# A change to a kernel

A Trainium2 kernel in raw Bass for eight cores. Each change is traced through the code before it is run; then its result is given, and at the end why.

## The inputs

From the reference program:

~~~python
D_MODEL = 1024
BATCH = 4
SEQ = 4096
DEPTH = 1
N_Q_HEADS = 16
N_KV_HEADS = 4
HEAD_DIM = 64
Q_WIDTH = N_Q_HEADS * HEAD_DIM
KV_WIDTH = N_KV_HEADS * HEAD_DIM
WINDOW = 128
BLOCK = 128
GMLP_WIDTH = 1024
GMLP_GROUPS = 8
GMLP_GROUP_DIM = GMLP_WIDTH // GMLP_GROUPS
CHUNK = 128
D_FF = 4 * D_MODEL
LN_EPS = 1e-5
DEEPNORM_ALPHA = (2 * DEPTH) ** 0.25
DEEPNORM_BETA = (8 * DEPTH) ** -0.25
IN_SPLITS = (Q_WIDTH, KV_WIDTH, KV_WIDTH, 2 * GMLP_WIDTH, D_MODEL, D_MODEL)
IN_WIDTH = sum(IN_SPLITS)
kernel_name = "hybrid_swa_gmlp_gated_deepnorm"
def setup_inputs(seed: int = 0) -> dict:
    key = jax.random.key(seed)
    ks = jax.random.split(key, 18)
    f32 = jnp.float32
    L = DEPTH
    def nrm(k, shape, s):
        return jax.random.normal(k, shape, f32) * s
    return {
        "x": jax.random.normal(ks[0], (BATCH, SEQ, D_MODEL), f32),
        "w_in": nrm(ks[1], (L, D_MODEL, IN_WIDTH), D_MODEL ** -0.5),
        "b_in": nrm(ks[2], (L, IN_WIDTH), 0.02),
        "attn_sinks": nrm(ks[3], (L, N_Q_HEADS), 0.5),
        "gmlp_ln_g": 1.0 + nrm(ks[4], (L, GMLP_WIDTH), 0.05),
        "gmlp_ln_b": nrm(ks[5], (L, GMLP_WIDTH), 0.02),
        "gmlp_w_s": nrm(ks[6], (L, GMLP_GROUPS, CHUNK, CHUNK), CHUNK ** -0.5),
        "gmlp_b_s": 1.0 + nrm(ks[7], (L, GMLP_GROUPS, CHUNK), 0.1),
        "w_branch_attn": nrm(ks[8], (L, Q_WIDTH, D_MODEL), Q_WIDTH ** -0.5),
        "w_branch_gmlp": nrm(ks[9], (L, GMLP_WIDTH, D_MODEL), GMLP_WIDTH ** -0.5),
        "w_out": nrm(ks[10], (L, D_MODEL, D_MODEL), DEEPNORM_BETA * D_MODEL ** -0.5),
        "ln1_g": 1.0 + nrm(ks[11], (L, D_MODEL), 0.05),
        "ln1_b": nrm(ks[12], (L, D_MODEL), 0.02),
        "w_up": nrm(ks[13], (L, D_MODEL, D_FF), D_MODEL ** -0.5),
        "w_down": nrm(ks[14], (L, D_FF, D_MODEL), DEEPNORM_BETA * D_FF ** -0.5),
        "ln2_g": 1.0 + nrm(ks[15], (L, D_MODEL), 0.05),
        "ln2_b": nrm(ks[16], (L, D_MODEL), 0.02),
    }
~~~

## The kernel

This version passes the check below. Parts that the changes do not touch are left out, as marked.

~~~python
import contextlib
import numpy as np
import concourse.bass as bass
import concourse.mybir as mybir
from concourse.bass_utils import run_bass_kernel_spmd
F32 = mybir.dt.float32
BF16 = mybir.dt.bfloat16
AF = mybir.ActivationFunctionType
ALU = mybir.AluOpType
AX = mybir.AxisListType
D = 1024
SEQ = 4096
# ... lines 13 to 15 left out
NB = 8
G = NB * 128
# ... lines 18 to 23 left out
NEG = -1.0e30
class Buf:
    __slots__ = ("name", "last_w", "readers")
    def __init__(self, name):
        self.name = name
        self.last_w = None
        self.readers = []
class Op:
    __slots__ = ("eng", "fn", "deps", "dma", "chan", "ndma", "signal", "ev_sem", "ev_val", "cost", "table", "alt", "lead")
    def __init__(self, eng, fn, dma, chan, ndma):
        self.eng = eng
        self.fn = fn
        self.deps = set()
# ... lines 37 to 42 left out
        self.cost = 0.2
# ... lines 44 to 47 left out
class Prog:
# ... lines 49 to 52 left out
    def op(self, eng, fn, reads=(), writes=(), dma=False, chan=None, ndma=1):
        o = Op(eng, fn, dma, chan, ndma)
        for b in reads:
            if b.last_w is not None:
                o.deps.add(b.last_w)
        for b in writes:
            if b.last_w is not None:
                o.deps.add(b.last_w)
            for r in b.readers:
                o.deps.add(r)
        for b in reads:
            b.readers.append(o)
        for b in writes:
            b.last_w = o
            b.readers = []
        o.deps.discard(o)
        if dma:
            if chan is None:
                chan = (list(writes) + list(reads))[0]
            o.chan = chan
        self.ops[eng].append(o)
        return o
    @staticmethod
    def alias_after(new_bufs, old_bufs):
        acc = []
        for b in old_bufs:
            if b.last_w is not None:
                acc.append(b.last_w)
            acc += b.readers
        for nb in new_bufs:
            nb.readers = nb.readers + acc
    def schedule(self):
# ... lines 85 to 92 left out
        while True:
# ... lines 94 to 120 left out
            _, at, e, pos, o, home = best
# ... lines 122 to 138 left out
    def build(self, final_waits=()):
        nc = self.nc
        self.schedule()
        for e in ENGS:
            for o in self.ops[e]:
                keep = set()
# ... lines 145 to 160 left out
        seen = set()
# ... lines 162 to 166 left out
        with contextlib.ExitStack() as st:
# ... lines 168 to 183 left out
            def run(eng_name, eng, tail=()):
                known = {}
                for o in prog.ops[eng_name]:
# ... lines 187 to 191 left out
                    for k, (s, v) in need.items():
                        if known.get(k, 0) >= v:
                            continue
                        eng.wait_ge(s, v)
# ... lines 196 to 204 left out
                for o in tail:
                    eng.wait_ge(o.ev_sem, o.ev_val)
            @block.tensor
            def _(eng):
                run("pe", eng)
            @block.scalar
            def _(eng):
                run("act", eng)
            @block.vector
            def _(eng):
                run("dve", eng)
            @block.gpsimd
            def _(eng):
                run("pool", eng)
            @block.sync
            def _(eng):
                run("sp", eng, tail=final_waits)
def build_program():
    nc = bass.Bass("TRN2", target_bir_lowering=False)
    def din(name, shape):
        return nc.dram_tensor(name, list(shape), F32, kind="ExternalInput").ap()
    NW = 33
    xt_d = din("xt", [2 * NG, 4, 128, 1024])
    wz_d = din("wz", [2, 4, 128, 1024])
    xh_d = din("xh", [128, 1024])
    wst_d = din("wst", [NW - 2, 128, 4096])
    x_d = din("x", [TOK, D])
    bcol_d = din("bcol", [128, 52])
# ... lines 233 to 244 stand in the diff
        def sb(name, shape, dt=F32):
            return st.enter_context(nc.sbuf_tensor(name, list(shape), dt))
        P = Prog(nc)
        xT = sb("xT_s", [128, 8 * (G + 128)], BF16)
        xp = {"h": xT[:, 0:1024].rearrange("p (k t) -> p k t", k=8),
              0: xT[:, 1024:5120].rearrange("p (k t) -> p k t", k=8), 1: xT[:, 5120:9216].rearrange("p (k t) -> p k t", k=8)}
        reg1 = sb("reg1", [128, 8192], F32)
        reg2 = sb("reg2", [128, 2, 8, 512], BF16)
        reg3 = sb("reg3", [128, 2, 8, 512], BF16)
        reg4 = sb("reg4", [128, 2, 8, 512], BF16)
        VW = 66
        KD = 4 * (G + 128)
        regK = sb("regK", [128, KD + (NB + 1) * 4 * VW], BF16)
        ring = [sb("ring%d" % i, [128, 4096], BF16) for i in range(NSLOT)]
        scr = sb("scr", [128, 12, 512], F32)
# ... lines 260 to 282 stand in the diff
        r1b = reg1[:].bitcast(BF16)
        uT = r1b[:, 8192:16384].rearrange("p (e t) -> p e t", e=8)
        vln = r1b[:, 0:8192].rearrange("p (b f) -> p b f", b=NB)
        mixb = reg1[:].rearrange("p (h e t) -> p h e t", h=2, e=8)
        x1 = reg1[:].rearrange("p (b f) -> p b f", b=NB)
# ... lines 288 to 294 stand in the diff
        Vaug = regK[:, KD:].rearrange("p (b h w) -> p b h w", b=NB + 1, h=4)
        rK32 = regK[:, 0:6144].bitcast(F32)
        xres = [rK32[:, i * 1024:(i + 1) * 1024] for i in range(3)]
        bzv = rK32[:, 0:1024]
        B_ps = [Buf("ps%d" % i) for i in range(8)]
        B_h = [Buf("h%d" % i) for i in range(12)]
        B_ring = [[Buf("ring%d" % i)] for i in range(NSLOT)]
        B_st = [Buf("st%d" % i) for i in range(NST)]
        B_amx = [Buf("amx%d" % i) for i in range(3)]
        B_bes = [Buf("bes%d" % i) for i in range(3)]
        B_den = [Buf("den%d" % i) for i in range(2)]
        B_ablk = [Buf("ablk%d" % i) for i in range(2)]
        B_ln = Buf("ln")
        B_keep = [Buf("kk"), Buf("kv")]
        C = {n: Buf(n) for n in ("bcol", "hgate", "brow", "ident", "sinks", "wsT", "tril", "Cg", "wsTb", "masks", "mhalf", "ones", "warm")}
# ... lines 310 to 336 left out
        def flat2(b):
            return ps[:, b:b + 2, :].rearrange("p b n -> p (b n)")
# ... lines 339 to 341 left out
        def timed(o, cost, table=None):
            o.cost = cost
            o.table = table
            return o
# ... lines 346 to 352 left out
        def tt(out, in0, in1, op, R, W, eng="dve"):
            return timed(P.op(eng, lambda e: e.tensor_tensor(out=out, in0=in0, in1=in1, op=op), reads=R, writes=W), dve_cost(out))
        def stt(out, in0, scalar, in1, op0, op1, R, W):
            return timed(P.op("dve", lambda e: e.scalar_tensor_tensor(out=out, in0=in0, scalar=scalar, in1=in1, op0=op0, op1=op1),
                              reads=R, writes=W), dve_cost(out))
# ... lines 358 to 362 left out
        def act(out, in_, func, R, W, bias=0.0, scale=1.0):
            tab = "gelu" if func == AF.Gelu_apprx_tanh else "exp" if func == AF.Exp else None
            return timed(P.op("act", lambda e: e.activation(out=out, in_=in_, func=func, bias=bias, scale=scale), reads=R, writes=W),
                         0.28 + width(out) / 1120.0, tab)
        def either(out, in_, R, W, bias=None):
            func, b_ = (AF.Copy, 0.0) if bias is None else (AF.Identity, bias)
            o = timed(P.op("act", lambda e: e.activation(out=out, in_=in_, func=func, bias=b_, scale=1.0), reads=R, writes=W),
                      0.28 + width(out) / 1120.0)
            if bias is None:
                o.alt = (lambda e: e.tensor_copy(out=out, in_=in_), 0.17 + width(out) / 1500.0)
            else:
                o.alt = (lambda e: e.tensor_scalar(out=out, in0=in_, scalar1=bias, scalar2=None, op0=ALU.add), dve_cost(out))
            return o
        def cp(out, in_, R, W):
            return timed(P.op("dve", lambda e: e.tensor_copy(out=out, in_=in_), reads=R, writes=W), 0.17 + width(out) / 1500.0)
        def ld(dst, src, W, after=()):
            o = timed(P.op("sp", lambda e: e.dma_start(out=dst, in_=src), writes=W, dma=True), width(dst) / 600.0)
            o.deps.update(after)
            return o
        def mm8(out, lhs, rhs, R, W):
            pairs = [(lhs(k), rhs(k)) for k in range(8)]
            def f(e):
                r = None
                for k, (a, b) in enumerate(pairs):
                    r = e.matmul(out, lhsT=a, rhs=b, start=(k == 0), stop=(k == 7))
                return r
# ... lines 389 to 428 left out
        B_x = {"h": [Buf("xh")], 0: [Buf("x0_%d" % i) for i in range(4)], 1: [Buf("x1")]}
        def load_x(g, part):
# ... lines 431 to 435 left out
            timed(P.op("pool", lambda e: e.dma_start(out=dst, in_=src),
                       writes=B_x[part], dma=True, chan=B_x[part][0]), 1.7 if part == "h" else 6.7)
        B_bzv = Buf("bzv")
        B_cst = Buf("cst")
        r3f = reg3[:].rearrange("p h e t -> p (h e t)").bitcast(F32)
        rs["where"][(0, "zv", 0)] = 0
        rs["where"][(0, "zv", 1)] = 1
        rs["free"] = rs["free"][2:]
        rs["next"] = 2
        B_ring[0] = [Buf("r0_%d" % i) for i in range(4)]
        B_ring[1] = [Buf("r1_%d" % i) for i in range(4)]
        B_x[1] = [Buf("x1_%d" % i) for i in range(4)]
# ... lines 448 to 462 stand in the diff
        def first(dst, src, kp, B):
            timed(P.op("pool", lambda e: e.dma_start(out=dst[:, kp * 1024:(kp + 1) * 1024], in_=src[kp]),
                       writes=[B[kp]], dma=True), 1.65)
        cp(xflat[0][:, 0:1024], stage[0][0], [stage[0][1]], [B_x[0][0]])
        act(ring[0][:, 0:512], stage[1][0][:, 0:512], AF.Copy, [stage[1][1]], [B_ring[0][0]])
        cp(ring[0][:, 512:1024], stage[1][0][:, 512:1024], [stage[1][1]], [B_r00])
        for kp in range(1, 4):
            first(xflat[0], xt_d[0], kp, B_x[0])
# ... lines 471 to 473 left out
        for kp in range(4):
            first(xflat[1], xt_d[1], kp, B_x[1])
        def keep_busy(n, after):
            def f(e):
                r = None
                for _ in range(n):
                    r = e.matmul(ps[:, 5, :], lhsT=zero[:, 0:128], rhs=zero[:, 128:640], start=True, stop=True)
                return r
            o = timed(P.op("pe", f, reads=[B_zero], writes=[B_ps[5]]), 0.22 * n)
            o.deps.update(after)
            return o
        def spread_bias(after):
# ... lines 486 to 497 stand in the diff
        B_tri, B_idf = Buf("tri"), Buf("idf")
        def load_consts(after):
            ld(t2, trilT_d[:, :], [B_tri], after)
# ... lines 501 to 509 stand in the diff
            tt(wsTb[:], t01.rearrange("p (g t) -> p g t", g=8), t2.unsqueeze(1).broadcast_to([128, 8, 128]), ALU.mult,
               [B_cst, B_tri], [C["wsTb"]])
            cp(identb[:], idf, [B_idf], [C["ident"]])
            P.op("dve", lambda e: e.memset(ones, 1.0), writes=[C["ones"]])
        def spatial_bias():
# ... lines 515 to 518 left out
            timed(P.op("pe", fC, reads=[C["ones"], C["wsTb"]], writes=[B_ps[b], B_ps[b + 1]]), 0.45)
            for gi in range(8):
                stt(Cg[:, gi, :], ps[:, b + gi // 4, (gi % 4) * 128:(gi % 4 + 1) * 128], bcol[:, 40 + gi:41 + gi], Cg[:, gi, :],
                    ALU.mult, ALU.add, [B_ps[b + gi // 4], C["bcol"], C["Cg"]], [C["Cg"]])
        def prepare_sinks():
            ts(negsink[:], sinks[:], -1.0, ALU.mult, [C["sinks"]], [C["sinks"]])
            P.op("dve", lambda e: e.tensor_reduce(out=negsk4[:], in_=negsink[:].rearrange("p (h j) -> p h j", h=4), axis=AX.X, op=ALU.min),
                 reads=[C["sinks"]], writes=[C["sinks"]])
        def load_ln(idx, after=()):
            ld(lnbuf[:], lnrep_d[:, 2 * idx:2 * idx + 2, :], [B_ln], after)
# ... lines 529 to 540 left out
        def pipeline(n, stages, skew, hook=None):
            for t in range(n + max(skew)):
                for fn, sk in zip(stages, skew):
                    if 0 <= t - sk < n:
                        fn(t - sk)
                if hook is not None:
                    hook(t)
        out_ops = []
        def group(g, prev, bzv_buf):
            B_bzv = bzv_buf
            B_vln = [Buf("vln%d" % b) for b in range(NB)]
            B_uT = [[Buf("uT") for _ in range(2)] for _ in range(8)]
            B_sg = [Buf("sg0"), Buf("sg1")]
            if prev is None:
                for b in range(NB):
                    Prog.alias_after([B_vln[b]] + B_uT[b], [b_ for _, b_ in stage])
            else:
                for b in range(NB):
                    Prog.alias_after([B_vln[b]], [prev["x1"][b // 2]])
                for e_ in range(8):
# ... lines 561 to 566 stand in the diff
            wz = [wz0, wz1]
            zc = [dict() for _ in range(NB)]
            def zv_evac(blk, b2):
                zt, bzt = h2(6 + 2 * rot("zt", 3))
                tt(zt, flat2(b2), bzv, ALU.add, [B_ps[b2], B_ps[b2 + 1], B_bzv], bzt)
                act(zt, zt, AF.Gelu_apprx_tanh, bzt, bzt)
                zc[blk] = (zt, bzt)
            def zv_A(blk):
                b2 = bank2()
                xb4, xs = xp[blk // 4], slice(blk % 4 * 128, blk % 4 * 128 + 128)
                mm8(ps[:, b2, :], lambda k: xb4[:, k, xs], lambda k: wz[0][:, k, :], bz0 + B_x[blk // 4], [B_ps[b2]])
                mm8(ps[:, b2 + 1, :], lambda k: xb4[:, k, xs], lambda k: wz[1][:, k, :], bz1 + B_x[blk // 4], [B_ps[b2 + 1]])
# ... lines 579 to 641 left out
            def zu(e_, th):
# ... lines 643 to 646 left out
                act(uT[:, e_, th * 512:(th + 1) * 512], ps[:, b, :], AF.Gelu_apprx_tanh, [B_ps[b], C["bcol"]], [B_uT[e_][th]],
                    bias=bcol[:, 8 + e_:9 + e_])
            set_banks([0, 1, 2, 3, 4, 5])
            def spatial(gi, th):
                b = sbank()
                def f(e):
                    r = None
                    for b4 in range(4):
                        r = e.matmul(ps[:, b, b4 * 128:(b4 + 1) * 128], lhsT=vln[:, th * 4 + b4, gi * 128:(gi + 1) * 128], rhs=wsTb[:, gi, :],
                                     start=True, stop=True)
                    return r
                timed(P.op("pe", f, reads=B_vln[th * 4:th * 4 + 4] + [C["wsTb"]], writes=[B_ps[b]]), 0.23)
                tq, btq = h1(rot("tq", 3))
                stt(tq.rearrange("p (a t) -> p a t", a=4), ps[:, b, :].rearrange("p (a t) -> p a t", a=4), bcol[:, 32 + gi:33 + gi],
                    Cg[:, gi, :].unsqueeze(1).broadcast_to([128, 4, 128]), ALU.mult, ALU.add, [B_ps[b], C["bcol"], C["Cg"]], btq)
                tt(sgT[:, th, gi, :], tq, uT[:, gi, th * 512:(th + 1) * 512], ALU.mult, btq + [B_uT[gi][th]], [B_sg[th]])
            for e_ in range(8):
# ... lines 664 to 666 left out
                        rest.pop(0)()
                if e_ % 4 == 3:
                    release((g, "zu", e_ // 4))
                if e_ >= 4:
                    for th in range(2):
# ... lines 672 to 677 stand in the diff
            for c_ in range(2):
                for ip, (part, t0, n) in enumerate((("h", 0, 128), (0, 128, 512), (1, 640, 512))):
                    if part == "h" and g > 0:
                        continue
                    b = bank()
                    mm8(ps[:, b, 0:n], lambda k: wkv[:, k, c_ * 128:(c_ + 1) * 128], lambda k: xp[part][:, k, :], bkv + B_x[part], [B_ps[b]])
                    for half in range(2):
                        hk = 2 * c_ + half
                        pr = slice(half * 64, half * 64 + 64)
                        po = slice(64 - half * 64, 128 - half * 64)
                        for i, pd in enumerate((pr, po)):
                            act(kdT[pd, hk, t0:t0 + n], ps[pr, b, 0:n], AF.Identity, [B_ps[b], C["bcol"]], [B_kd[hk][ip + 3 * i]], bias=bcol[pr, 48 + hk:49 + hk])
                if c_ == 0:
                    for e_ in (4, 5):
                        for th in range(2):
                            spatial(e_, th)
            P.op("pool", lambda e: e.memset(Vaug[:, :, :, 64:65], 1.0), writes=[B_V[NB + 1]])
            if g > 0:
# ... lines 696 to 701 stand in the diff
                        spatial(6 + b0 // 5, th)
                nb_ = 1 if b0 == 0 else 2
                b = bank()
                def fv(e, b0=b0, nb_=nb_, b=b):
                    r = None
                    for i in range(nb_):
                        src, c0 = (xp["h"], 0) if b0 == 0 else (xp[(b0 - 1) // 4], (b0 + i - 1) % 4 * 128)
                        for k in range(8):
                            r = e.matmul(ps[:, b, i * 256:(i + 1) * 256], lhsT=src[:, k, c0:c0 + 128], rhs=wkv[:, k, 256:512],
                                         start=(k == 0), stop=(k == 7))
# ... lines 712 to 721 stand in the diff
            B_q = [[Buf("q") for _ in range(2)] for _ in range(8)]
            B_at = [Buf("at0"), Buf("at1")]
            if prev is None:
                Prog.alias_after(B_ablk, [B_zero])
                Prog.alias_after(B_at, [B_cst, B_tri, B_idf, C["ones"]])
            else:
                for th in range(2):
                    Prog.alias_after([B_at[th]], prev["h"][0][th])
                    Prog.alias_after([b_[th] for b_ in B_q], prev["h"][1][th])
            B_mb = [[Buf("mb") for _ in range(2)] for _ in range(8)]
            for th in range(2):
                Prog.alias_after([m[th] for m in B_mb], B_vln if th == 0 else [b for u in B_uT for b in u])
            B_mT = [Buf("mT0"), Buf("mT1")]
            gate = {}
            def q_unit(e_, th):
                w, bw = w8((g, "q", e_ // 4))
# ... lines 738 to 744 stand in the diff
                mm8(ps[:, b, :], lambda k: w[:, k, (e_ % 2) * 128:(e_ % 2 + 1) * 128], lambda k: xp[th][:, k, :],
                    bw + B_x[th], [B_ps[b]])
                tg, btg = h1(9 + rot("tg", 3))
                c0 = (0 if kind == "ga" else 8) + e_
                act(tg, ps[:, b, :], AF.Tanh, [B_ps[b], C["hgate"]], btg, bias=hgate[:, c0:c0 + 1], scale=0.5)
                gate[kind, e_, th] = (tg, btg)
            def branch_unit(kind, e_, th):
                w, bw = w8p((g, kind, e_ // 2), 1)
                b = bank()
                src, bs_ = (sgT, B_sg[th]) if kind == "gb" else (attnT, B_at[th])
                mm8(ps[:, b, :], lambda k: w[:, k, (e_ % 2) * 128:(e_ % 2 + 1) * 128], lambda k: src[:, th, k, :], bw + [bs_], [B_ps[b]])
                tg, btg = gate.pop((kind, e_, th))
                if kind == "gb":
                    stt(mixb[:, th, e_, :], tg, 1.0, ps[:, b, :], ALU.add, ALU.mult, btg + [B_ps[b]], [B_mb[e_][th]])
# ... lines 759 to 770 left out
            for e_ in range(8):
# ... lines 772 to 774 left out
                if e_ % 2 == 1:
                    gbs[-1].append(rel((g, "gb", e_ // 2)))
            gas = []
            for e_ in range(8):
                gas.append([lambda e_=e_: gate_unit("ga", e_, 0)])
                gas.append([lambda e_=e_: branch_unit("ga", e_, 0)])
            for i, q_ in enumerate(qs):
                dense.append([q_] if i < 7 else [q_, rel((g, "q", 0)), rel((g, "q", 1))])
                dense.append(gbs.pop(0))
            dense += gbs
            set_banks([5, 6, 7])
            units = [(th, hk, b) for th in range(2) for hk in range(4) for b in range(4)]
            NU = len(units)
            cx = [dict() for _ in units]
            def att_S(t):
                th, hk, bb = units[t]
# ... lines 791 to 840 stand in the diff
                c = cx[t]
# ... lines 842 to 852 stand in the diff
                c = cx[t]
                ai = (t // 4) % 3
                di = t % 2
                d = den[:, di, :]
                Ov = c["Ov"]
                tt(d[:, 0:4], Ov[:, :, 64:65].rearrange("p j o -> p (j o)"), bes[:, ai, 16 + bb * 4:20 + bb * 4], ALU.add, [B_ps[4], B_bes[ai]], [B_den[di]])
                P.op("dve", lambda e: e.reciprocal(out=d[:, 4:8], in_=d[:, 0:4]), reads=[B_den[di]], writes=[B_den[di]])
                bi = (t // 4) % 2
                tt(ablk[:, bi, bb, :].rearrange("p (j d) -> p j d", j=4), Ov[:, :, 0:64], d[:, 4:8].unsqueeze(2).broadcast_to([128, 4, 64]), ALU.mult,
                   [B_ps[4], B_den[di]], [B_ablk[bi]])
            def att_A(t):
                th, hk, bb = units[t]
                if bb != 3:
# ... lines 866 to 880 stand in the diff
            per = len(dense + gas[:6]) / NT
            done = 0
            for t in range(NT):
                if 0 <= t - 4 < NU:
# ... lines 885 to 903 left out
                if t == NU:
                    for th in range(2):
                        Prog.alias_after([B_mT[th]], [b_[th] for b_ in B_q])
            todo = todo[done:]
            B_xr = [Buf("xr%d" % i) for i in range(3)]
            Prog.alias_after(B_xr, B_kv)
# ... lines 910 to 916 stand in the diff
            for blk in range(3):
                load_xres(blk)
            set_banks(list(range(8)))
            for it in todo:
                for f_ in it:
                    f_()
            Prog.alias_after(B_x1[0:4], [m[0] for m in B_mb])
            oc = [dict() for _ in range(NB)]
            def o_A(blk):
                th, bb = blk // 4, blk % 4
                b2 = bank2()
                for half in range(2):
                    w, bw = w8((g, "o", half))
                    mm8(ps[:, b2 + half, :], lambda k: mixT[:, th, k, bb * 128:(bb + 1) * 128], lambda k: w[:, k, :], bw + [B_mT[th]], [B_ps[b2 + half]])
# ... lines 931 to 946 left out
            def o_C(blk):
                th, bb = blk // 4, blk % 4
# ... lines 949 to 951 left out
                def f(e):
                    r = None
                    for e_ in range(8):
                        r = e.transpose(out=XT[:, e_, :], in_=xb[:, e_ * 128:(e_ + 1) * 128], identity=identb[:])
                    return r
# ... lines 957 to 1006 left out
            B_bzn = None
            if g + 1 < NG:
                B_bzn = Buf("bzv")
                Prog.alias_after([B_bzn], B_xr)
                ld(bzv, bzv_d[:, :], [B_bzn])
            def mlp(fh, ups):
# ... lines 1013 to 1025 left out
                def dmm(blk, b2, quarter, halves):
                    th, bb = blk // 4, blk % 4
                    def f(e):
                        r = None
                        for fi in range(quarter * 4, quarter * 4 + 4):
                            for half in halves:
                                r = e.matmul(ps[:, b2 + half, :], lhsT=hreg[fi // 8][:, th, fi % 8, bb * 128:(bb + 1) * 128],
                                             rhs=wd[quarter][:, fi % 4, half * 512:(half + 1) * 512], start=(fi == 0), stop=(fi == 15))
                        return r
# ... lines 1035 to 1037 left out
                def dcol(blk, bk, c0, n):
                    th, bb = blk // 4, blk % 4
                    def f(e):
                        r = None
                        for fi in range(16):
                            r = e.matmul(ps[:, bk, 0:n], lhsT=hreg[fi // 8][:, th, fi % 8, bb * 128:(bb + 1) * 128],
                                         rhs=wd[fi // 4][:, fi % 4, c0:c0 + n], start=(fi == 0), stop=(fi == 15))
                        return r
# ... lines 1046 to 1049 left out
                def d_A(blk):
# ... lines 1051 to 1058 left out
                    r2, br2 = h2(2 * rot("r2", 3))
# ... lines 1060 to 1077 left out
                    else:
# ... lines 1079 to 1082 left out
                        P.op("dve", lambda e: e.tensor_tensor_reduce(out=r2, in0=xb_, in1=flat2(b2), scale=1.0, scalar=0.0, op0=ALU.add, op1=ALU.add,
                                                                     accum_out=t[:, 0:1]),
# ... lines 1085 to 1093 left out
                    dc[blk] = (r2, br2, s)
                def d_C(blk):
                    r2, br2, s = dc[blk]
                    row0 = g * G + blk * 128
                    t = lst[:, s, :]
                    if g == NG - 1 and blk == NB - 1:
                        for half in range(2):
                            hs = slice(half * 512, (half + 1) * 512)
                            stt(r2[:, hs], r2[:, hs], t[:, 12:13], lnbuf[:, 0, hs], ALU.subtract, ALU.mult, [br2[half], B_st[s], B_ln], [br2[half]])
                        for half in range(2):
                            hs = slice(half * 512, (half + 1) * 512)
                            stt(r2[:, hs], r2[:, hs], t[:, 15:16], lnbuf[:, 1, hs], ALU.mult, ALU.add, [br2[half], B_st[s], B_ln], [br2[half]])
                            out_ops.append(P.op("sp", (lambda hs: lambda e: e.dma_start(out=y_d[row0:row0 + 128, hs], in_=r2[:, hs]))(hs),
                                                reads=[br2[half]], dma=True))
                    else:
# ... lines 1109 to 1116 stand in the diff
                if fh == 0:
                    for blk in range(NB):
                        d_A(blk)
                else:
                    for blk in range(NB):
                        d_A(blk)
                        d_C(blk)
                for i in range(4):
# ... lines 1125 to 1131 stand in the diff
            carry = group(g, carry, B_bzv)
        P.build(final_waits=out_ops)
    mybir.codegen_inst_isa_subclasses(nc)
    return nc
def _rep(v, n=128):
    return np.ascontiguousarray(np.broadcast_to(np.asarray(v, np.float32)[None], (n,) + tuple(np.shape(v))))
def kernel(x, w_in, b_in, attn_sinks, gmlp_ln_g, gmlp_ln_b, gmlp_w_s, gmlp_b_s,
           w_branch_attn, w_branch_gmlp, w_out, ln1_g, ln1_b, w_up, w_down, ln2_g, ln2_b):
    f = lambda a: np.ascontiguousarray(np.asarray(a, dtype=np.float32))
# ... lines 1141 to 1143 left out
    bq = b[0:1024].reshape(8, 128).T
    bzu = b[1536:2560].reshape(8, 128).T
    bga = b[3584:4608].reshape(8, 128).T
    bgg = b[4608:5632].reshape(8, 128).T
    gcol = f(gmlp_ln_g)[0].reshape(8, 128).T
    gbcol = f(gmlp_ln_b)[0].reshape(8, 128).T
    bk = b[1024:1280].reshape(4, 64).T
    bkd = np.concatenate([bk, bk], axis=0)
    bcol = f(np.concatenate([bq, bzu, bga, bgg, gcol, gbcol, bkd], axis=1))
# ... lines 1153 to 1167 stand in the diff
    w_up0, w_dn0, w_o0 = f(w_up)[0], f(w_down)[0], f(w_out)[0]
    wa0, wg0 = f(w_branch_attn)[0], f(w_branch_gmlp)[0]
    def pieces(a):
        return np.transpose(a.reshape(128, 4, 1024), (1, 0, 2))
    wz = f(np.stack([pieces(tile(w_in0, c, 512)) for c in (2560, 3072)]))
    slots = [tile(w_in0, c, 512) for c in (1536, 2048, 1024, 0, 512)]
    slots += [np.concatenate([tile(w_in0, 4608 + i * 256, 256), tile(wg0, i * 256, 256)], axis=1) for i in range(4)]
    slots += [np.concatenate([tile(w_in0, 3584 + i * 256, 256), tile(wa0, i * 256, 256)], axis=1) for i in range(4)]
# ... lines 1176 to 1179 left out
    wst = f(np.stack(slots))
    shared = {
        "wst": wst, "wz": wz, "bcol": bcol, "brow": brow, "bzv": bzv, "lnrep": lnrep, "sinks": sinks,
# ... lines 1183 to 1185 left out
    for c in range(NCORES):
        bi, half = c // 2, c % 2
# ... lines 1188 to 1204 left out
    for c in range(NCORES):
        bi, half = c // 2, c % 2
        out[bi, half * TOK:(half + 1) * TOK] = res.results[c]["y"]
    return out
~~~

## The check

Each version is built for the chip and then run in the instruction-level simulator with its race detector on. The run must end, and the outputs must be finite and agree with the reference within bounds. A version can fail by a data race, a semaphore race, a deadlock, NaN or inf, wrong values, a read of memory that it has not written, or a refusal by the build. The simulator fills memory that was never written with NaN and refuses most reads of bytes that still belong to an earlier tile.

## Change 1, to the kernel above

~~~diff
--- before.py
+++ after.py
@@ -233,12 +233,12 @@
     brow_d = din("brow", [128, 256])
     bzv_d = din("bzv", [128, 1024])
     lnrep_d = din("lnrep", [128, 4, 1024])
-    sinks_d = din("sinks", [128, 16])
+    sinks_d = din("sinks", [128, 8])
     wsT_d = din("wsT", [128, 8, 128])
     trilT_d = din("trilT", [128, 128])
     bs_d = din("bs", [128, 1024])
-    amask_d = din("amask", [128, 256])
-    amask0_d = din("amask0", [128, 256])
+    amask_d = din("amask", [128, 384])
+    amask0_d = din("amask0", [128, 384])
     ident_d = din("ident", [128, 128])
     y_d = nc.dram_tensor("y", [TOK, D], F32, kind="ExternalOutput").ap()
     with contextlib.ExitStack() as st:
@@ -260,23 +260,26 @@
         lnbuf = sb("lnbuf", [128, 2, 1024], F32)
         Cg = sb("Cg", [128, 8, 128], F32)
         wsTb = sb("wsTb", [128, 8, 128], BF16)
-        masks = sb("masks", [128, 2, 256], F32)
-        ablk = sb("ablk", [128, 2, 4, 256], BF16)
+        lnf = lnbuf[:].rearrange("p a n -> p (a n)")
+        ablk = lnf[:, 0:1024].bitcast(BF16).rearrange("p (a b n) -> p a b n", a=2, b=4)
+        masks = lnf[:, 1024:1792].rearrange("p (a n) -> p a n", a=2)
+        brow = lnf[:, 1792:2048]
+        VX = sb("VX", [128, 2, NB, 4, VW], BF16)
+        Vlo, Vhi = VX[:, 0], VX[:, 1]
         bcol = sb("bcol_s", [128, 52])
         hgate = sb("hgate", [128, 16])
-        brow = sb("brow_s", [128, 256])
-        keep = sb("keep", [128, 4 * 128 + 4 * 64], BF16)
+        keep = xT[:, 0:768]
         kpk, kpv = keep[:, 0:512].rearrange("p (h t) -> p h t", h=4), keep[:, 512:768].rearrange("p (h d) -> p h d", h=4)
         identb = sb("identb", [128, 128], BF16)
-        sinks = sb("sinks_s", [128, 16])
-        negsink = sb("negsink", [128, 16])
+        sinks = sb("sinks_s", [128, 8])
+        negsink = sb("negsink", [128, 8])
         negsk4 = sb("negsk4", [128, 4])
         mhalf = sb("mhalf", [128, 1])
         NST = 4
         lst = sb("lst", [128, NST, 16])
         fin = sb("fin", [128, 24])
         B_fin = Buf("fin")
-        amx = sb("amx", [128, 3, 8])
+        amx = sb("amx", [128, 3, 16])
         bes = sb("bes", [128, 3, 32])
         den = sb("den", [128, 2, 8])
         ps = st.enter_context(nc.psum_tensor("ps", [128, 8, 512], F32))
@@ -288,7 +291,7 @@
         sgT = reg2
         x1T = reg2
         attnT = reg3
-        qT = reg4
+        qT = reg4[:].rearrange("p h e t -> p h (e t)").rearrange("p h (k s c q) -> p h k s c q", k=4, s=8, c=2)
         mixT = reg4
         hreg = [reg3, reg4]
         kdT = regK[:, 0:KD].rearrange("p (h t) -> p h t", h=4)
@@ -448,15 +451,15 @@
         warm = sb("warm", [128, 2])
         P.op("dve", lambda e: e.memset(warm[:], 0.0), writes=[C["warm"]])
         act(warm[:, 1:2], warm[:, 0:1], AF.Gelu_apprx_tanh, [C["warm"]], [C["warm"]])
-        rowz, ones1 = lnbuf[0:1, 0, :], lnbuf[0:1, 1, 0:128]
-        P.op("dve", lambda e: e.memset(ones1, 1.0), writes=[B_ln])
-        zero = ablk[:].rearrange("p a b c -> p (a b c)")
+        rowz, ones1 = scr[0:1, 0:2, :].rearrange("p a n -> p (a n)"), scr[0:1, 2, 0:128]
+        P.op("dve", lambda e: e.memset(ones1, 1.0), writes=[B_h[2]])
+        zero = ablk.rearrange("p a b c -> p (a b c)")
         B_zero = Buf("zero")
         P.op("dve", lambda e: e.memset(zero[:, 0:640], 0.0), writes=[B_zero])
         stage = [(reg1[:, i * 1024:(i + 1) * 1024], Buf("stage%d" % i)) for i in range(2)]
         ld(stage[0][0], xt_d[0, 0], [stage[0][1]])
         ld(stage[1][0], wz_d[0, 0], [stage[1][1]])
-        ld(rowz, bzv_d[0:1, :], [B_ln])
+        ld(rowz, bzv_d[0:1, :], B_h[0:2])
         ld(bcol[:], bcol_d[:, :], [C["bcol"]])
         xflat = {th: xp[th].rearrange("p k t -> p (k t)") for th in range(2)}
         B_r00 = Buf("r0_0b")
@@ -486,12 +489,17 @@
             def f(e):
                 e.matmul(ps[:, 6, :], lhsT=ones1, rhs=rowz[:, 0:512], start=True, stop=True)
                 return e.matmul(ps[:, 7, :], lhsT=ones1, rhs=rowz[:, 512:1024], start=True, stop=True)
-            timed(P.op("pe", f, reads=[B_ln], writes=[B_ps[6], B_ps[7]]), 1.8).deps.add(after)
+            timed(P.op("pe", f, reads=B_h[0:3], writes=[B_ps[6], B_ps[7]]), 1.8).deps.add(after)
             cp(bzv, flat2(6), [B_ps[6], B_ps[7]], [B_bzv])
         keep_busy(24, [])
         ring_pump()
         load_x(0, "h")
         P.op("dve", lambda e: e.memset(mhalf[:], -0.5), writes=[C["mhalf"]])
+        B_vx = Buf("vx")
+        for half in range(2):
+            rows, rest_ = slice(half * 64, half * 64 + 64), slice(64 - half * 64, 128 - half * 64)
+            P.op("dve", (lambda half, r: lambda e: e.memset(VX[r, half], 0.0))(half, rest_), writes=[B_vx]).cost = 1.2
+            P.op("dve", (lambda half, r: lambda e: e.memset(VX[r, half, :, :, 64:65], 1.0))(half, rows), writes=[B_vx]).cost = 0.2
         ts(hgate[:], bcol[:, 16:32], 0.5, ALU.mult, [C["bcol"]], [C["hgate"]])
         t01, t2, idf = r3f[:, 0:1024], r3f[:, 1024:1152], r3f[:, 1152:1280]
         ones = r3f[:, 1280:1344].bitcast(BF16)
@@ -501,9 +509,11 @@
             ld(t01, wsT_d.rearrange("p g t -> p (g t)"), [B_cst], after)
             ld(idf, ident_d[:, :], [B_idf], after)
             ld(Cg[:].rearrange("p g t -> p (g t)"), bs_d[:, :], [C["Cg"]], after)
+        def load_masks(after=()):
+            ld(brow, brow_d[:, :], [C["brow"]], after)
+            ld(masks[:, 0, :], amask_d[:, :], [C["masks"]], after)
         def load_more_consts(after):
-            ld(brow[:], brow_d[:, :], [C["brow"]], after)
-            ld(masks[:, 0, :], amask_d[:, :], [C["masks"]], after)
+            load_masks(after)
             ld(sinks[:], sinks_d[:, :], [C["sinks"]], after)
             ld(masks[:, 1, :], amask0_d[:, :], [C["masks"]], after)
         def prepare_consts():
@@ -561,6 +571,8 @@
                     Prog.alias_after(B_uT[e_], [prev["x1"][4 + e_ // 2]])
                 Prog.alias_after(B_sg, prev["x1T"])
                 B_bzv = prev["bzv"]
+                Prog.alias_after(B_ablk + [C["masks"], C["brow"]], [B_ln])
+                load_masks()
             set_banks(list(range(8)))
             wz0, bz0 = w8((g, "zv", 0))
             wz1, bz1 = w8((g, "zv", 1))
@@ -672,6 +684,16 @@
                         spatial(e_ - 4, th)
             B_kd = [[Buf("kd") for _ in range(6)] for _ in range(4)]
             B_V = [Buf("V") for _ in range(NB + 2)]
+            B_vl, B_vh = [Buf("vl") for _ in range(NB)], [Buf("vh") for _ in range(NB)]
+            for b_ in B_vl + B_vh:
+                b_.last_w = B_vx.last_w if prev is None else None
+            if prev is not None:
+                Prog.alias_after(B_vl + B_vh, prev["vx"])
+            def split_v(b0, n):
+                lo, hi = max(b0, 1), min(b0 + n, NB)
+                if b0 + n > lo:
+                    either(Vlo[0:64, lo - 1:b0 + n - 1, :, 0:64], Vaug[0:64, lo:b0 + n, :, 0:64], B_V[lo:b0 + n], B_vl[lo - 1:b0 + n - 1])
+                either(Vhi[64:128, b0:hi, :, 0:64], Vaug[64:128, b0:hi, :, 0:64], B_V[b0:hi], B_vh[b0:hi])
             B_kv = [b_ for row in B_kd for b_ in row] + B_V
             Prog.alias_after(B_kv, [B_bzv])
             wkv, bkv = w8((g, "kv", 0))
@@ -696,6 +718,7 @@
                 P.op("pool", lambda e: e.tensor_copy(out=kdT[:, :, 0:128], in_=kpk), reads=[B_keep[0]],
                      writes=[B_kd[hk][i] for hk in range(4) for i in (0, 3)]).cost = 0.8
                 P.op("pool", lambda e: e.tensor_copy(out=Vaug[:, 0, :, 0:64], in_=kpv), reads=[B_keep[1]], writes=[B_V[0]]).cost = 0.5
+                split_v(0, 1)
             for b0 in (0, 1, 3, 5, 7) if g == 0 else (1, 3, 5, 7):
                 if b0 in (1, 5):
                     for th in range(2):
@@ -712,10 +735,12 @@
                     return r
                 timed(P.op("pe", fv, reads=bkv + (B_x["h"] if b0 == 0 else B_x[0] if b0 < 5 else B_x[1]), writes=[B_ps[b]]), 0.87 * nb_)
                 tt(Vaug[:, b0:b0 + nb_, :, 0:64], ps[:, b, 0:nb_ * 256].rearrange("p (b h d) -> p b h d", b=nb_, h=4),
-                   brow[:].rearrange("p (h d) -> p h d", h=4).unsqueeze(1).broadcast_to([128, nb_, 4, 64]), ALU.add,
+                   brow.rearrange("p (h d) -> p h d", h=4).unsqueeze(1).broadcast_to([128, nb_, 4, 64]), ALU.add,
                    [B_ps[b], C["brow"]], B_V[b0:b0 + nb_])
+                split_v(b0, nb_)
             release((g, "kv", 0))
             if g + 1 < NG:
+                Prog.alias_after(B_keep, B_x["h"])
                 P.op("pool", lambda e: e.tensor_copy(out=kpk, in_=kdT[:, :, G:G + 128]), reads=[B_kd[hk][i] for hk in range(4) for i in (2, 5)],
                      writes=[B_keep[0]]).cost = 0.8
                 P.op("pool", lambda e: e.tensor_copy(out=kpv, in_=Vaug[:, NB, :, 0:64]), reads=[B_V[NB]], writes=[B_keep[1]]).cost = 0.5
@@ -738,7 +763,8 @@
                 b = bank()
                 mm8(ps[:, b, :], lambda k: w[:, k, (e_ % 4) * 128:(e_ % 4 + 1) * 128], lambda k: xp[th][:, k, :],
                     bw + B_x[th], [B_ps[b]])
-                either(qT[:, th, e_, :], ps[:, b, :], [B_ps[b], C["bcol"]], [B_q[e_][th]], bcol[:, e_:e_ + 1])
+                either(qT[:, th, e_ // 2, :, e_ % 2, :], ps[:, b, :].rearrange("p (s q) -> p s q", s=8), [B_ps[b], C["bcol"]], [B_q[e_][th]],
+                       bcol[:, e_:e_ + 1])
             def gate_unit(kind, e_, th):
                 w, bw = w8p((g, kind, e_ // 2), 0)
                 b = bank()
@@ -791,50 +817,57 @@
                 blk = th * 4 + bb
                 def f(e):
                     r = None
-                    for cb in range(2):
-                        for b_ in range(2):
-                            hq = hk * 4 + cb * 2 + b_
-                            base = (hq % 2) * 64
-                            r = e.matmul(ps[:, b_, cb * 256:(cb + 1) * 256], lhsT=qT[base:base + 64, th, hq // 2, bb * 128:(bb + 1) * 128],
-                                         rhs=kdT[base:base + 64, hk, blk * 128:blk * 128 + 256], start=True, stop=True)
+                    for sub in range(2):
+                        for p_ in range(2):
+                            base = p_ * 64
+                            r = e.matmul(ps[:, p_, sub * 192:(sub + 1) * 192],
+                                         lhsT=qT[base:base + 64, th, hk, 2 * bb + sub].rearrange("p c q -> p (c q)"),
+                                         rhs=kdT[base:base + 64, hk, blk * 128 + sub * 64:blk * 128 + sub * 64 + 192], start=True, stop=True)
                     return r
-                P.op("pe", f, reads=[B_q[2 * hk][th], B_q[2 * hk + 1][th]] + B_kd[hk], writes=[B_ps[0], B_ps[1]]).cost = 0.5
+                P.op("pe", f, reads=[B_q[2 * hk][th], B_q[2 * hk + 1][th]] + B_kd[hk], writes=[B_ps[0], B_ps[1]]).cost = 0.37
                 ms, bms = h2(2 * rot("ms", 2))
                 mi = 1 if (g == 0 and blk == 0) else 0
                 ai = (t // 4) % 3
                 mx = amx[:, ai, :]
-                o = P.op("dve", lambda e: e.tensor_tensor_reduce(
-                    out=ms.rearrange("p (j s) -> p j s", j=4), in0=flat2(0).rearrange("p (j s) -> p j s", j=4),
-                    in1=masks[:, mi, :].unsqueeze(1).broadcast_to([128, 4, 256]), scale=1.0, scalar=-3.0e38, op0=ALU.add, op1=ALU.max,
-                    accum_out=mx[:, bb:bb + 1]), reads=[B_ps[0], B_ps[1], C["masks"]], writes=bms + [B_amx[ai]])
-                o.cost = 1.43
-                stt(mx[:, 4 + bb:5 + bb], mx[:, bb:bb + 1], -0.125, negsk4[:, hk:hk + 1], ALU.mult, ALU.min, [B_amx[ai], C["sinks"]], [B_amx[ai]])
+                mk = masks[:, mi, :].rearrange("p (s n) -> p s n", s=2)
+                mv = ms[:, 0:768].rearrange("p (s a n) -> p s a n", s=2, a=2)
+                for sub in range(2):
+                    o = P.op("dve", (lambda sub: lambda e: e.tensor_tensor_reduce(
+                        out=mv[:, sub], in0=ps[:, 0:2, sub * 192:(sub + 1) * 192], in1=mk[:, sub].unsqueeze(1).broadcast_to([128, 2, 192]),
+                        scale=1.0, scalar=-3.0e38, op0=ALU.add, op1=ALU.max, accum_out=mx[:, 2 * bb + sub:2 * bb + sub + 1]))(sub),
+                        reads=[B_ps[0], B_ps[1], C["masks"]], writes=[bms[0] if sub == 0 else bms[1], B_amx[ai]])
+                    o.cost = 0.65
+                stt(mx[:, 8 + 2 * bb:10 + 2 * bb], mx[:, 2 * bb:2 * bb + 2], -0.125, negsk4[:, hk:hk + 1].broadcast_to([128, 2]), ALU.mult, ALU.min,
+                    [B_amx[ai], C["sinks"]], [B_amx[ai]])
                 pt, bpt = h1(4 + rot("P", 3))
-                p16 = pt.bitcast(BF16)
-                act(p16, ms, AF.Exp, bms + [B_amx[ai]], bpt, bias=mx[:, 4 + bb:5 + bb], scale=0.125)
+                p16 = pt.bitcast(BF16)[:, 0:768].rearrange("p (a n) -> p a n", a=2)
+                for sub in range(2):
+                    act(p16[:, :, sub * 192:(sub + 1) * 192], mv[:, sub], AF.Exp, bms + [B_amx[ai]], bpt,
+                        bias=mx[:, 8 + 2 * bb + sub:9 + 2 * bb + sub], scale=0.125)
                 cx[t].update(p16=p16, bpt=bpt)
                 if bb == 3:
                     bt = bes[:, ai, :]
                     P.op("pool", lambda e: e.tensor_tensor(
-                        out=bt[:, 0:16].rearrange("p (b j) -> p b j", b=4), in0=negsink[:, hk * 4:hk * 4 + 4].unsqueeze(1).broadcast_to([128, 4, 4]),
-                        in1=mx[:, 4:8].unsqueeze(2).broadcast_to([128, 4, 4]), op=ALU.subtract), reads=[B_amx[ai], C["sinks"]], writes=[B_bes[ai]])
+                        out=bt[:, 0:16].rearrange("p (b j) -> p b j", b=8), in0=negsink[:, hk * 2:hk * 2 + 2].unsqueeze(1).broadcast_to([128, 8, 2]),
+                        in1=mx[:, 8:16].unsqueeze(2).broadcast_to([128, 8, 2]), op=ALU.subtract), reads=[B_amx[ai], C["sinks"]], writes=[B_bes[ai]])
                     act(bt[:, 16:32], bt[:, 0:16], AF.Exp, [B_bes[ai]], [B_bes[ai]], scale=-1.0)
             def att_T(t):
                 c = cx[t]
                 b = 2 + rot("ptb", 2)
-                PTp = ps[:, b, :].bitcast(BF16).rearrange("p (j c q) -> p j c q", j=4, c=2)
+                PTp = ps[:, b, :].bitcast(BF16)
                 def f(e):
                     r = None
-                    for j in range(4):
-                        pj = (j % 2) * 2 + j // 2
-                        for cc in range(2):
-                            r = e.transpose(out=PTp[:, j, cc, :], in_=c["p16"][:, pj * 256 + cc * 128:pj * 256 + (cc + 1) * 128], identity=identb[:])
+                    for p_ in range(2):
+                        for i in range(3):
+                            r = e.transpose(out=PTp[:, (p_ * 3 + i) * 128:(p_ * 3 + i + 1) * 128], in_=c["p16"][:, p_, i * 128:(i + 1) * 128],
+                                            identity=identb[:])
                     return r
-                timed(P.op("pe", f, reads=c["bpt"] + [C["ident"]], writes=[B_ps[b]]), 0.45)
+                timed(P.op("pe", f, reads=c["bpt"] + [C["ident"]], writes=[B_ps[b]]), 0.34)
                 pts, bpts = h1(7 + rot("PT", 2))
-                c["pts"] = pts.bitcast(BF16).rearrange("p (j c q) -> p j c q", j=4, c=2)
+                pv = pts.bitcast(BF16)[:, 0:768]
+                c["pts"] = pv.rearrange("p (a i q) -> p a i q", a=2, i=3)
                 c["bpts"] = bpts
-                either(pts.bitcast(BF16), ps[:, b, :].bitcast(BF16), [B_ps[b]], bpts)
+                either(pv, PTp[:, 0:768], [B_ps[b]], bpts)
             def att_V(t):
                 th, hk, bb = units[t]
                 blk = th * 4 + bb
@@ -842,11 +875,13 @@
                 Ov = ps[:, 4, 0:512].rearrange("p (j w) -> p j w", w=128)
                 def f(e):
                     r = None
-                    for j in range(4):
-                        for cc in range(2):
-                            r = e.matmul(Ov[:, j, 0:65], lhsT=c["pts"][:, j, cc, :], rhs=Vaug[:, blk + cc, hk, 0:65], start=(cc == 0), stop=(cc == 1))
+                    for sub in range(2):
+                        for p_ in range(2):
+                            out = Ov[:, 2 * sub + p_, 0:65]
+                            e.matmul(out, lhsT=c["pts"][:, p_, 2 * sub, :], rhs=Vaug[:, blk + sub, hk, 0:65], start=True, stop=False)
+                            r = e.matmul(out, lhsT=c["pts"][:, p_, 1, :], rhs=(Vhi if sub else Vlo)[:, blk, hk, 0:65], start=False, stop=True)
                     return r
-                timed(P.op("pe", f, reads=c["bpts"] + [B_V[blk], B_V[blk + 1], B_V[NB + 1]], writes=[B_ps[4]]), 0.25)
+                timed(P.op("pe", f, reads=c["bpts"] + [B_V[blk], B_V[blk + 1], B_V[NB + 1], B_vl[blk], B_vh[blk]], writes=[B_ps[4]]), 0.25)
                 c["Ov"] = Ov
             def att_C(t):
                 th, hk, bb = units[t]
@@ -866,15 +901,17 @@
                     return
                 bi = (t // 4) % 2
                 b = 2 + rot("ptb", 2)
-                AT = ps[:, b, :].bitcast(BF16).rearrange("p (e q) -> p e q", e=2)
+                AT = ps[:, b, :].bitcast(BF16)
                 def f(e):
                     r = None
-                    for e2 in range(2):
-                        for b4 in range(4):
-                            r = e.transpose(out=AT[:, e2, b4 * 128:(b4 + 1) * 128], in_=ablk[:, bi, b4, e2 * 128:(e2 + 1) * 128], identity=identb[:])
+                    for b4 in range(4):
+                        for sub in range(2):
+                            r = e.transpose(out=AT[:, (2 * b4 + sub) * 128:(2 * b4 + sub + 1) * 128], in_=ablk[:, bi, b4, sub * 128:(sub + 1) * 128],
+                                            identity=identb[:])
                     return r
                 timed(P.op("pe", f, reads=[B_ablk[bi], C["ident"]], writes=[B_ps[b]]), 0.45)
-                either(attnT[:, th, 2 * hk:2 * hk + 2, :], AT, [B_ps[b]], [B_at[th]])
+                either(attnT[:, th, 2 * hk:2 * hk + 2, :].rearrange("p c (s q) -> p s c q", s=8), AT.rearrange("p (s c q) -> p s c q", s=8, c=2),
+                       [B_ps[b]], [B_at[th]])
             SK = 5
             NT = NU + SK
             todo = dense + gas
@@ -910,7 +947,8 @@
             B_x1 = [Buf("x1_%d" % b) for b in range(NB)]
             B_x1T = [Buf("x1T%d" % b) for b in range(NB)]
             Prog.alias_after(B_x1T, B_sg)
-            load_ln(0, [B_at[0].last_w])
+            Prog.alias_after([B_ln], B_ablk + [C["masks"], C["brow"]])
+            load_ln(0)
             def load_xres(blk):
                 row0 = g * G + blk * 128
                 ld(xres[blk % 3], x_d[row0:row0 + 128, :], [B_xr[blk % 3]])
@@ -1109,8 +1147,8 @@
                         if spread(blk):
                             ahead(tt(t[:, 3:4], t[:, 1:2], t[:, 15:16], ALU.mult, [B_st[s]], [B_st[s]], eng="pool"))
                             act(r2, r2, AF.Identity, br2 + [B_st[s]], br2, bias=t[:, 3:4], scale=t[:, 15:16])
-                            tt(r2, r2, lnbuf[:, 0, :], ALU.mult, br2 + [B_ln], br2, eng="pool").cost = 2.0
-                            tt(r2, r2, lnbuf[:, 1, :], ALU.add, br2 + [B_ln], br2, eng="pool").cost = 2.0
+                            tt(r2, r2, lnbuf[:, 0, :], ALU.mult, br2 + [B_ln], br2, eng="pool").cost = 2.4
+                            tt(r2, r2, lnbuf[:, 1, :], ALU.add, br2 + [B_ln], br2, eng="pool" if blk < NB - 2 else "dve").cost = 2.4 if blk < NB - 2 else 1.3
                         else:
                             ln_affine(r2, br2, s, r2, br2)
                         out_ops.append(P.op("sp", lambda e: e.dma_start(out=y_d[row0:row0 + 128, :], in_=r2), reads=br2, dma=True))
@@ -1125,7 +1163,7 @@
                     release((g, "dn", fh * 4 + i))
             mlp(0, ups)
             mlp(1, [])
-            return {"bzv": B_bzn, "x1": B_x1, "x1T": B_x1T, "xres": B_xr,
+            return {"vx": B_vl + B_vh, "bzv": B_bzn, "x1": B_x1, "x1T": B_x1T, "xres": B_xr,
                     "h": [[[B_hT[1][fi][th] for fi in range(h * 8, h * 8 + 8)] for th in range(2)] for h in range(2)]}
         carry = None
         for g in range(NG):
@@ -1153,15 +1191,22 @@
     brow = f(_rep(b[1280:1536]))
     bzv = f(_rep(b[2560:3584]))
     lnrep = f(np.stack([_rep(f(ln1_g)[0]), _rep(f(ln1_b)[0]), _rep(f(ln2_g)[0]), _rep(f(ln2_b)[0])], axis=1))
-    sinks = _rep(f(attn_sinks)[0])
+    sk = f(attn_sinks)[0].reshape(4, 2, 2)
+    sinks = f(np.concatenate([_rep(sk[:, c, :].reshape(8), 64) for c in range(2)], axis=0))
     wsT = f(np.transpose(f(gmlp_w_s)[0], (2, 0, 1)))
     si = np.arange(128)
     trilT = f((si[:, None] <= si[None, :]).astype(np.float32))
     bs = f(_rep(f(gmlp_b_s)[0].reshape(1024)))
-    m_prev = np.where(si[None, :] > si[:, None], 0.0, NEG)
-    m_cur = np.where(si[None, :] <= si[:, None], 0.0, NEG)
-    amask = f(np.concatenate([m_prev, m_cur], axis=1))
-    amask_first = f(np.concatenate([np.full_like(m_prev, NEG), m_cur], axis=1))
+    qi, ki = (np.arange(128) % 64)[:, None], np.arange(192)[None, :]
+    m_all = []
+    for first_blk in range(2):
+        m_sub = []
+        for sub in range(2):
+            kpos, qpos = ki + 64 * sub, qi + 64 * sub + 128
+            ok = (qpos - kpos >= 0) & (qpos - kpos < 128) & ((kpos >= 128) | (first_blk == 0))
+            m_sub.append(np.where(ok, 0.0, NEG))
+        m_all.append(f(np.concatenate(m_sub, axis=1)))
+    amask, amask_first = m_all
     ident = f(np.eye(128, dtype=np.float32))
     def tile(w, c0, n):
         return np.transpose(w[:, c0:c0 + n].reshape(-1, 128, n), (1, 0, 2)).reshape(128, -1)
~~~

### Trace

1. The hunks in order.
- Inputs: `sinks` becomes [128, 8], both masks [128, 384].
- SBUF: `ablk`, `masks`, `brow` become views of `lnbuf`; new `VX` [128, 2, 8, 4, 66] bf16; `keep` becomes `xT[:, 0:768]`; `amx` 16 wide.
- `qT` is viewed as (k=4, s=8, c=2, q=64).
- `rowz`, `ones1` move to `scr` slots 0 to 2 under `B_h[0:3]`; `spread_bias` reads those.
- Four memsets of `VX` under `B_vx`.
- `load_masks` is split out and repeated for later groups after an alias on `B_ln`.
- `B_vl`, `B_vh`, `split_v`, called after each `Vaug` write.
- `alias_after(B_keep, B_x["h"])`.
- `q_unit` evacuation into the new `qT`.
- `att_S` (banks 0, 1), `att_T` (banks 2, 3), `att_V` (bank 4), `att_A` reshaped for 64-query sub-blocks.
- `B_ln` is aliased after `B_ablk`, `masks`, `brow` before `load_ln(0)`.
- One final add changes engine; `"vx"` joins the carry; the host builds new sinks and masks.

2. Space. Freed per partition: masks 2048, ablk 4096, brow 1024, keep 1536, sinks and negsink 64, total 8768 bytes. Added: `VX` 2·8·4·66·2 = 8448, `amx` 96, total 8544. The net is a fall of 224 bytes.

3. Views of `lnbuf` (2048 floats). `ablk` takes 0:1024, `masks` 1024:1792 (2 × 384), `brow` 1792:2048: disjoint. Can `load_ln(0)` overwrite them early? `alias_after([B_ln], B_ablk + [C["masks"], C["brow"]])` gives it all their readers, and the `zero` users are reached through `B_ablk`, aliased after `B_zero`. For g = 1 the reverse alias puts `load_masks()` and the `ablk` writes after the readers of `B_ln`. `masks[:, 1]` is not reloaded, but `mi` is 1 only when `g == 0 and blk == 0`. The dropped wait on `B_at[0].last_w` is replaced by that alias.

4. `rowz` and `ones1`. They are written under `B_h[0:2]` and `B_h[2]`, read under `B_h[0:3]`; later scratch writes under the same names wait on that reader. `h1` and `h2` are left out; their index is taken as the slot of `scr` and `B_h`.

5. `keep` inside `xp["h"]`. The pool copies into `kpk`, `kpv` come after `alias_after(B_keep, B_x["h"])`, which holds the K matmuls and `fv` for b0 = 0, all recorded earlier. For g > 0 the K loop skips part "h" and b0 starts at 1, so `xp["h"]` is not read again. Whether `load_x(1, "h")` is called is in lines left out.

6. `VX`. half 0 zeroes `Vlo` rows 64:128 and sets `Vlo[0:64, ..., 64]` to 1; half 1 mirrors this for `Vhi`. `B_vx.last_w` is the fourth memset, chained to the other three by write-after-write. `split_v(0,1)`: lo 1, `1 > 1` false, `Vhi[0]` from `Vaug[0]`. `split_v(1,2)`: `Vlo[0:2]` from `Vaug[1:3]`, `Vhi[1:3]`. `split_v(7,2)`: `Vlo[6:8]` from `Vaug[7:9]`, `Vhi[7:8]`. All eight blocks of both are written, columns 0:65 covered, partitions matching between source and destination.

7. Scores. Feature chunk e_ holds heads 2e_ and 2e_+1 on partition halves, so `lhsT` [64, 128] has column (c, q) for head 4hk + 2c + p_. Host `sk[hk, c, p]` is replicated on partitions 64c to 64c+63 at column 2hk + p, agreeing with `negsink[:, hk*2:hk*2+2]`; the h=4 reduce now spans 2 columns. The key range ends at 7·128 + 64 + 192 = 1152 = G + 128 for blk 7. Row tile 0 writes only bank 0 and row tile 64 only bank 1, so no bank is shared between row tiles. Each matmul has `start=True, stop=True` on its own columns.

8. Values path. `p16[:, p_]` holds sub 0 in 0:192 and sub 1 in 192:384. Transpose i=0 is sub 0 on the previous block, i=1 is sub 0 on current keys 0:64 above sub 1 on previous keys 64:128, i=2 is sub 1 on the current block. `Vlo[blk]` is `Vaug[blk+1]` rows 0:64 and `Vhi[blk]` is `Vaug[blk]` rows 64:128, with zeros elsewhere, as needed. In bank 4 each start/accumulate pair ends before the next `start=True`; the Trainium skill, PSUM — Partial Sum Buffer, states that matmuls complete in program order and that `first_mm` clears bits, not data. `Ov` index 2·sub + p_ meets `bes` column 16 + (2bb + sub)·2 + p_. In `att_A` the transposed tile has partitions (p_, d) and columns (c, q), which the `p s c q` view of `attnT` places correctly. The arithmetic is consistent.

9. The scratch `ms`. `h2(2 * rot("ms", 2))` gives slots 0,1 or 2,3, 1024 floats, with `bms[0]` naming floats 0:512 and `bms[1]` 512:1024, the split that `br2[half]` uses with `slice(half * 512, ...)`. `mv[:, 0]` is floats 0:384, `mv[:, 1]` is 384:768. The sub 1 reduce declares `bms[1]` only, yet writes 384:512, which belongs to `bms[0]`. Is every other access to those bytes ordered? Readers in the same unit: both `act` calls read `bms`, so they wait on both reduces. Earlier readers: unit t−2's two Exp calls read `bms[0]` and `bms[1]`, so the sub 1 write waits on them through `bms[1]`. Earlier users of the slot under `B_h[0]` or `B_h[2]` alone, such as `tq` from `h1(rot("tq", 3))`: the sub 0 reduce waits on them through `bms[0]`, and the sub 1 reduce depends on sub 0 through its write of `B_amx[ai]`.

10. Later writers of slots 0 and 2. A write under `bms[0]` waits on the readers of `bms[0]`, which include the Exp calls, and these completed after the sub 1 reduce. The misnamed range is closed by transitive order on both sides, provided `build` keeps same-engine dependences; that filter is left out.

11. The two Exp calls both write `bpt`, into interleaved disjoint columns; the transposes read `bpt` after the second, which depends on the first. `pts` and `PTp` use 0:768 only, all written before the copy. `mx[:, 8:16]` is fully written by bb = 0 to 3 before the pool subtract at bb = 3.

12. Operands. The reduce has one PSUM input [128, 2, 192] over banks 0 and 1 and one broadcast SBUF input. In `stt` the `in1` is [128, 1] broadcast to [128, 2]. Pool instructions touch SBUF only. The transposes write bf16 at multiples of 128 elements with unit step. `VX` memsets start at partition 0 or 64 with 64 partitions. `lhsT` merges (c q) over contiguous 128 elements. Masked entries are −1e30 and the bias is bounded above by the negated sinks; the shared maximum over two heads cancels.

13. Weighing. No fault follows from the printed lines. The riskiest new access is the sub 1 reduce writing floats 384:512 under `bms[1]`, closed by `reads=bms + [B_amx[ai]]` on the Exp calls and the `B_amx[ai]` chain. Next come the reuse of `lnbuf` and of `xT[:, 0:768]`, closed by their `alias_after` lines. The version is expected to pass, with a race on one of these aliases as the likeliest alternative.

Verdict before the run: it passes the check (chance of passing: 66 in 100).

### Result

The version passed the check. It also gave the right result on a Trainium2 chip.

## Why change 1 passed

A near version failed with a data race:

~~~text
RaceCondition: Serialization hazard (Pool instruction with Q7 core 0 writing SBUF partitions 64-79 then Pool instruction with Q7 core 4 writing SBUF partitions 64-79): the earlier instruction is Pool instruction #27 and engine Pool is only synchronized with Pool instructions through #26 when the current instruction issues; two Q7 cores both reading, or both writing, the same 16 SBUF partitions at the same time can corrupt data and hang the Pool engine (seen on trn2 hardware). Make the Pool engine wait for the earlier instruction's completion before it issues the current one.
Earlier instruction:
[cut]
~~~

From that version to this one:

~~~diff
--- before.py
+++ after.py
@@ -499,6 +499,6 @@
         for half in range(2):
             rows, rest_ = slice(half * 64, half * 64 + 64), slice(64 - half * 64, 128 - half * 64)
-            P.op("pool", (lambda half, r: lambda e: e.memset(VX[r, half], 0.0))(half, rest_), writes=[B_vx]).cost = 2.0
-            P.op("pool", (lambda half, r: lambda e: e.memset(VX[r, half, :, :, 64:65], 1.0))(half, rows), writes=[B_vx]).cost = 0.3
+            P.op("dve", (lambda half, r: lambda e: e.memset(VX[r, half], 0.0))(half, rest_), writes=[B_vx]).cost = 1.2
+            P.op("dve", (lambda half, r: lambda e: e.memset(VX[r, half, :, :, 64:65], 1.0))(half, rows), writes=[B_vx]).cost = 0.2
         ts(hgate[:], bcol[:, 16:32], 0.5, ALU.mult, [C["bcol"]], [C["hgate"]])
         t01, t2, idf = r3f[:, 0:1024], r3f[:, 1024:1152], r3f[:, 1152:1280]
@@ -693,8 +693,6 @@
                 lo, hi = max(b0, 1), min(b0 + n, NB)
                 if b0 + n > lo:
-                    P.op("pool", lambda e: e.tensor_copy(out=Vlo[0:64, lo - 1:b0 + n - 1, :, 0:64], in_=Vaug[0:64, lo:b0 + n, :, 0:64]),
-                         reads=B_V[lo:b0 + n], writes=B_vl[lo - 1:b0 + n - 1]).cost = 0.9
-                P.op("pool", lambda e: e.tensor_copy(out=Vhi[64:128, b0:hi, :, 0:64], in_=Vaug[64:128, b0:hi, :, 0:64]),
-                     reads=B_V[b0:hi], writes=B_vh[b0:hi]).cost = 0.9
+                    either(Vlo[0:64, lo - 1:b0 + n - 1, :, 0:64], Vaug[0:64, lo:b0 + n, :, 0:64], B_V[lo:b0 + n], B_vl[lo - 1:b0 + n - 1])
+                either(Vhi[64:128, b0:hi, :, 0:64], Vaug[64:128, b0:hi, :, 0:64], B_V[b0:hi], B_vh[b0:hi])
             B_kv = [b_ for row in B_kd for b_ in row] + B_V
             Prog.alias_after(B_kv, [B_bzv])
~~~

The most exposed place is the new work on `VX`, where every instruction that writes it covers half the partitions: memsets on `VX[r, half]`, and the `split_v` copies on `0:64` and `64:128`.

In the near version these ran on `"pool"`. The message names two Pool instructions writing partitions 64-79, one through Q7 core 0 and one through core 4, with no wait. The pair is cut. The earlier one is likely a 64-partition instruction starting at partition 64, such as the `Vhi[64:128, ...]` copy, and the later one a 128-partition or otherwise differently placed Pool write. `P.op` links only through shared `Buf` objects, so two writes that share none get no dependence from it.

The rule comes from the message: two Q7 cores both reading, or both writing, the same 16 partitions at once is a hazard. The Trainium skill, GPSIMD Engine Reference, warns that consecutive Pool instructions do not order the cores. On trn2 this has been seen to corrupt data and hang the engine, as the message says; the near version was not run on a chip.

Here `P.op("dve", ...)` and `either(...)` keep these instructions on VectorE or ScalarE. The printed Pool compute instructions that remain, such as the `kpk` and `kpv` copies, all span 128 partitions from partition 0.

The trace in hindsight. Steps 3, 5, 6 and 8 to 10 carried the forecast by closing the aliases, the `VX` coverage and the misnamed `ms` range. None named the Pool core hazard that the near version hit; of what bears on it, step 12 checked only the start partition and partition count of the memsets and that Pool touches SBUF only. Step 4 took the slot indexing of the left-out `h1` and `h2` on assumption, step 5 left `load_x(1, "h")` open, and step 10 rested on the left-out filter in `build`. The passing run shows no race from any of the three in the schedule built.

To carry over. When a change adds instructions that cover only part of the partitions, such as `64:128`, check which engine runs them. On Pool, check that a wait or an explicit drain separates them from earlier Pool instructions in which a different Q7 core also reads, or also writes, the same 16 partitions, even those of other tensors.
